# A change to a kernel

A Trainium2 kernel in Tile for eight cores. Each change is traced through the code before it is run; then its result is given, and at the end why.

## The inputs

From the reference program:

~~~python
D_MODEL = 1024
BATCH = 1
SEQ = 512
DEPTH = 2
CHUNK = 64
N_MIXERS = 4
Q_BLOCK = 128
EPS = 1e-6
SUBLN_EPS = 1e-5
NEG = -1e30
N_BUCKETS = 32
MAX_DISTANCE = 128
N_ATT_HEADS = 8
DA_HEADS = N_ATT_HEADS
DA_DIM = D_MODEL // (2 * DA_HEADS)
DA_VDIM = 2 * DA_DIM
CONV_WIDTH = 31
SA_HEADS = N_ATT_HEADS
SA_DIM = D_MODEL // SA_HEADS
SA_LATENT = 256
IDX_HEADS = 8
IDX_DIM = 64
TOPK_MAX = 256
SA_QBLOCK = 64
SA_IN = D_MODEL + SA_LATENT + IDX_HEADS * IDX_DIM + IDX_DIM + IDX_HEADS
SG_CHUNK = 128
SG_WIDTH = 2 * D_MODEL
SG_GROUPS = 8
FFN_DIM = 2816
FFN_CONV = 3
kernel_name = "hybrid_streaming_interleaved_trunk"
~~~

The reference program's inputs, by name, type and shape, before any split over the cores:

~~~text
x: bfloat16 [1, 512, 1024]
c: bfloat16 [1, 1024]
rel_table: bfloat16 [32, 8]
ada_w: bfloat16 [2, 1024, 6144]
ada_b: bfloat16 [2, 6144]
norm_g: bfloat16 [2, 2, 1024]
final_g: bfloat16 [1024]
da_w_in: bfloat16 [1, 1024, 3072]
da_lam: bfloat16 [1, 4, 64]
da_subln_g: bfloat16 [1, 128]
da_w_out: bfloat16 [1, 1024, 1024]
cv_w_pw1: bfloat16 [1, 1024, 2048]
cv_b_pw1: bfloat16 [1, 2048]
cv_w_dw: bfloat16 [1, 31, 1024]
cv_b_dw: bfloat16 [1, 1024]
cv_ln_g: bfloat16 [1, 1024]
cv_ln_b: bfloat16 [1, 1024]
cv_w_pw2: bfloat16 [1, 1024, 1024]
cv_b_pw2: bfloat16 [1, 1024]
sa_w_in: bfloat16 [0, 1024, 1864]
sa_kv_g: bfloat16 [0, 256]
sa_w_uk: bfloat16 [0, 256, 8, 128]
sa_w_uv: bfloat16 [0, 256, 8, 128]
sa_w_out: bfloat16 [0, 1024, 1024]
sg_w_in: bfloat16 [0, 1024, 4096]
sg_b_in: bfloat16 [0, 4096]
sg_ln_g: bfloat16 [0, 2048]
sg_ln_b: bfloat16 [0, 2048]
sg_w_s: bfloat16 [0, 8, 128, 128]
sg_b_s: bfloat16 [0, 8, 128]
sg_w_out: bfloat16 [0, 2048, 1024]
sg_b_out: bfloat16 [0, 1024]
ff_w_up: bfloat16 [2, 1024, 5632]
ff_w_dw: bfloat16 [2, 3, 5632]
ff_b_dw: bfloat16 [2, 5632]
ff_w_down: bfloat16 [2, 2816, 1024]
~~~

## The kernel

This version passes the check below.

~~~python
import numpy as np
import concourse.bass as bass
from concourse import mybir
BF = mybir.dt.bfloat16
F32 = mybir.dt.float32
I32 = mybir.dt.int32
F16 = mybir.dt.float16
ACTF = mybir.ActivationFunctionType
OP = mybir.AluOpType
AX = mybir.AxisListType
GROUPS = [list(range(8))]
NEG = -1e30
LAM0 = 0.2
MW = (128, 128, 96)
def input_shard_spec():
    e = ("core_a", "core_b", "hbm")
    return {
        "rel_table": (None, e),
        "ff_w_down": (None, e, None),
        "cv_w_dw": (None, None, e),
        "cv_b_dw": (None, e),
    }
def _onehot():
    rel = np.arange(-511, 129)
    n = np.abs(rel)
    large = np.full_like(n, 8)
    for i, t in enumerate((12, 16, 23, 32, 46, 64, 91)):
        large = np.where(n >= t, 9 + i, large)
    b = np.where(n < 8, n, large) + np.where(rel > 0, 16, 0)
    oh = np.zeros((32, 640), np.float32)
    oh[b, np.arange(640)] = 1.0
    return oh
RS = -5.0 / 16.0
def kernel(tc, ins, outs):
    import ml_dtypes
    nc = tc.nc
    out = outs[0]
    pid = nc.sync.partition_id()
    oh_dram = nc.inline_tensor(_onehot().astype(ml_dtypes.bfloat16), name="bucket_onehot")
    fv_dram = nc.dram_tensor("fv_scratch", [1, 640], BF)
    eng = {mybir.EngineType.PE, mybir.EngineType.Activation, mybir.EngineType.DVE, mybir.EngineType.SP, mybir.EngineType.Pool}
    with tc.sbuf_pool(name="wp", bufs=1) as wp, tc.sbuf_pool(name="work", bufs=2) as sp, \
            tc.psum_pool(name="ps", bufs=5) as pp, tc.psum_pool(name="po", bufs=1) as pop, \
            tc.psum_pool(name="pb", bufs=2) as pbp, tc.manual_schedule(engines=eng):
        def load(dst, src):
            nc.sync.dma_start(out=dst, in_=src)
        def psum():
            return pp.tile([128, 512], F32, name="ps")
        def psumb(dt=BF):
            return pbp.tile([128, 1024], dt, name="pb")
        def bc(ap, n):
            return ap.unsqueeze(2).to_broadcast([ap.shape[0], ap.shape[1], n])
        def bck(ap):
            return ap.unsqueeze(1).to_broadcast([128, 8, ap.shape[1]])
        V_AB, V_NG, NV1 = 0, 12, 44
        vrow = wp.tile([NV1, 128], BF, name="vrow")
        crow = wp.tile([8, 128], BF, name="crow")
        load(crow[:], ins["c"][0].rearrange("(k p) -> k p", p=128))
        xt = wp.tile([128, 4, 1024], BF, name="xt")
        def load_x(i):
            load(xt[:, i], ins["x"][0, 128 * i:128 * i + 128])
        load_x(0)
        load_x(1)
        ada = [wp.tile([128, 8, 3, 256], BF, name=f"ada{l}") for l in range(2)]
        def load_ada(l, jj, k0):
            load(ada[l][:, k0:k0 + 4, jj, :],
                 ins["ada_w"][l, 128 * k0:128 * k0 + 512, bass.ds(pid * 256 + 2048 * jj, 256)]
                 .rearrange("(k p) c -> p k c", p=128))
        for k0 in (0, 4):
            load_ada(0, 0, k0)
        for a in range(2):
            load(vrow[V_AB + 6 * a:V_AB + 6 * a + 6],
                 ins["ada_b"][:, :].rearrange("l (j q) -> (l j) q", j=3)[:, bass.ds(pid * 256 + 128 * a, 128)])
        tabc = wp.tile([32, 1], BF, name="tabc")
        oh = wp.tile([32, 640], BF, name="oh")
        win = wp.tile([128, 3, 8, 128], BF, name="win")
        def load_win(j, k0):
            load(win[:, j, k0:k0 + 4, :],
                 ins["da_w_in"][0, 128 * k0:128 * k0 + 512, bass.ds(pid * 128 + 1024 * j, 128)]
                 .rearrange("(k p) c -> p k c", p=128))
        load_win(0, 0)
        load(vrow[V_NG:V_NG + 32], ins["norm_g"][:, :, :].rearrange("l n (k p) -> (l n k) p", p=128))
        load(tabc[:], ins["rel_table"][:, :])
        load(oh[:], oh_dram[:, :])
        load_win(0, 4)
        load_win(1, 0)
        V_FG, V_LG, V_LB, V_PB2, V_BD, V_B1, NV2 = 0, 8, 16, 24, 32, 33, 35
        vrow2 = wp.tile([NV2, 128], BF, name="vrow2")
        sgrow = wp.tile([1, 128], BF, name="sgrow")
        lamr = wp.tile([128, 4, 64], BF, name="lamr")
        xo_row = wp.tile([64, 1024], BF, name="xo_row")
        drow = wp.tile([8, 2, 352], BF, name="drow")
        cwr = wp.tile([31, 128], BF, name="cwr")
        bm = wp.tile([128, 512], BF, name="bm")
        wout = wp.tile([128, 8, 1024], BF, name="wout")
        def load_bm():
            load(bm[:], bass.AP(fv_dram, 0, [[1, 128], [1, 512]]))
        def load_rest0():
            small = [(vrow2[V_BD:V_BD + 1], ins["cv_b_dw"][:, :]), (cwr[:], ins["cv_w_dw"][0])]
            for off, nm in ((V_FG, "final_g"), (V_LG, "cv_ln_g"), (V_LB, "cv_ln_b"), (V_PB2, "cv_b_pw2")):
                src = ins[nm][:] if nm == "final_g" else ins[nm][0]
                small.append((vrow2[off:off + 8], src.rearrange("(k p) -> k p", p=128)))
            for i in range(2):
                small.append((vrow2[V_B1 + i:V_B1 + i + 1], ins["cv_b_pw1"][:, bass.ds(pid * 128 + 1024 * i, 128)]))
            for l in range(2):
                for g in range(2):
                    small.append((drow[3 * l:3 * l + 3, g], ins["ff_w_dw"][l, :, bass.ds(pid * 352 + 2816 * g, 352)]))
                    small.append((drow[6 + l:7 + l, g], ins["ff_b_dw"][l:l + 1, bass.ds(pid * 352 + 2816 * g, 352)]))
            for jj in (1, 2):
                for k0 in (0, 4):
                    load_ada(0, jj, k0)
            for h in range(2):
                load(xo_row[32 * h:32 * h + 32], ins["x"][0, bass.ds(pid * 32 + 256 * h, 32), :])
            for r in range(8):
                load(wout[:, r], ins["da_w_out"][0, 128 * r:128 * r + 128])
            return small
        wup, wdn = [], []
        def load_ff(l):
            up = wp.tile([128, 8, 2, 352], BF, name=f"wup{l}", tag=("wup0", "wout")[l])
            dn = wp.tile([128, 3, 1024], BF, name=f"wdn{l}", tag=("wdn0", "win")[l])
            wup.append(up)
            wdn.append(dn)
            nc.vector.memset(up[0:1, 0, 0, 0:2], 0.0)
            for k in range(0, 8, 2):
                for g in range(2):
                    load(up[:, k:k + 2, g], ins["ff_w_up"][l, 128 * k:128 * k + 256, bass.ds(pid * 352 + 2816 * g, 352)]
                         .rearrange("(k p) c -> p k c", p=128))
            for m in range(3):
                load(dn[:MW[m], m], ins["ff_w_down"][l, 128 * m:128 * m + MW[m]])
        pw1 = wp.tile([128, 8, 2, 128], BF, name="pw1")
        pw2 = wp.tile([128, 8, 1024], BF, name="pw2")
        def load_rest1():
            nc.vector.memset(ada[1][0:1, 0, 0, 0:2], 0.0)
            for jj in range(3):
                for k0 in (0, 4):
                    load_ada(1, jj, k0)
            for g in range(2):
                load(pw1[:, :, g], ins["cv_w_pw1"][0, :, bass.ds(pid * 128 + 1024 * g, 128)].rearrange("(k p) c -> p k c", p=128))
        def load_pw2():
            nc.vector.memset(pw2[0:1, 0, 0:2], 0.0)
            for r in range(8):
                load(pw2[:, r], ins["cv_w_pw2"][0, 128 * r:128 * r + 128])
        warm = wp.tile([128, 256], BF, name="warm")
        nc.vector.memset(warm[:], 0.0)
        ident = wp.tile([128, 128], BF, name="ident")
        nc.gpsimd.memset(ident[:], 0.0)
        nc.gpsimd.affine_select(out=ident[:], in_=ident[:], compare_op=OP.not_equal, fill=1.0, base=0,
                                pattern=[[-1, 128]], channel_multiplier=1)
        identh = wp.tile([128, 128], F16, name="identh")
        nc.vector.tensor_copy(identh[:], ident[:])
        anti = wp.tile([128, 128], BF, name="anti")
        nc.gpsimd.memset(anti[:], 0.0)
        nc.gpsimd.affine_select(out=anti[:], in_=anti[:], compare_op=OP.not_equal, fill=1.0, base=-127,
                                pattern=[[1, 128]], channel_multiplier=1)
        ones = wp.tile([128, 128], BF, name="ones")
        nc.vector.memset(ones[:], 1.0 / 1024.0)
        e_hi = float(np.float32(1024e-6).astype(ml_dtypes.bfloat16))
        e_lo = float(np.float32(1024e-6 - e_hi).astype(ml_dtypes.bfloat16))
        epsr = wp.tile([128, 32], BF, name="epsr")
        nc.vector.memset(epsr[:], 0.0)
        nc.vector.memset(epsr[0:1, :], e_hi)
        nc.vector.memset(epsr[32:33, :], e_lo)
        def warm_pe(n):
            ps = psum()
            for _ in range(n):
                nc.tensor.matmul(ps[:, 0:256], warm[:, 0:128], warm[:], start=True, stop=True)
        warm_pe(7)
        pv = psumb()
        nc.tensor.transpose(pv[:, 0:8], crow[:], ident[:8, :8])
        cT = wp.tile([128, 8], F32, name="cT")
        nc.vector.tensor_copy(cT[:], pv[:, 0:8])
        cth = wp.tile([128, 8], F32, name="cth")
        nc.scalar.activation(cth[:], cT[:], ACTF.Tanh, scale=0.5)
        nc.vector.scalar_tensor_tensor(out=cth[:], in0=cth[:], scalar=1.0, in1=cT[:], op0=OP.add, op1=OP.mult)
        cact = wp.tile([128, 8], F16, name="cact")
        nc.vector.tensor_scalar(out=cact[:], in0=cth[:], scalar1=0.5, scalar2=None, op0=OP.mult)
        warm_pe(10)
        vT = wp.tile([128, NV1], F32, name="vT")
        def early_cols():
            pv = psumb()
            nc.tensor.transpose(pv[:, 0:NV1], vrow[:], ident[:NV1, :NV1])
            nc.vector.tensor_copy(vT[:, 0:V_NG], pv[:, 0:V_NG])
            nc.vector.tensor_scalar(out=vT[:, V_NG:NV1], in0=pv[:, V_NG:NV1], scalar1=RS, scalar2=None, op0=OP.mult)
        mods = {}
        def allgather(mine, every, pat, stream):
            with tc.collective(replica_groups=GROUPS, shared_outs=[every], sems=1, stream=stream) as cc:
                (r,) = cc.sems
                inc = cc.remote_dma_broadcast_einops(every, mine, remote_sem=r, repeat=pat)
                cc.wait_inc(r, inc, acquire=[every])
        def alltoall(mine, every, pat, stream):
            with tc.collective(replica_groups=GROUPS, shared_outs=[every], sems=1, stream=stream) as cc:
                (r,) = cc.sems
                inc = cc.remote_dma_broadcast_einops(every, mine, remote_sem=r, rearrange=pat)
                cc.wait_inc(r, inc, acquire=[every])
        def ada_part(l, jjs, tag):
            n = len(jjs)
            ps = psum()
            for i, jj in enumerate(jjs):
                for a in range(2):
                    c0 = 2 * i + a
                    for k in range(8):
                        nc.tensor.matmul(ps[:, c0:c0 + 1], ada[l][:, k, jj, 128 * a:128 * a + 128], cact[:, k:k + 1],
                                         start=(k == 0), stop=(k == 7))
            return lambda: ada_send(l, jjs, tag, ps)
        def ada_send(l, jjs, tag, ps):
            n = len(jjs)
            mine = wp.tile([128, n, 2], F32, name=f"am{tag}")
            bias = vT[:, V_AB:V_AB + 12].rearrange("p (a x) -> p x a", a=2)[:, 3 * l + jjs[0]:3 * l + jjs[0] + n]
            nc.vector.tensor_tensor(out=mine[:], in0=ps[:, 0:2 * n].rearrange("p (j c) -> p j c", c=2), in1=bias, op=OP.add)
            ev = wp.tile([128, n, 16], F32, name=f"ae{tag}")
            allgather(mine[:], ev[:].rearrange("p j (r c) -> p j r c", c=2), "R p j c -> S p j R c", "ada")
            for i, jj in enumerate(jjs):
                mods[(l, 2 * jj)] = ev[:, i, 0:8]
                mods[(l, 2 * jj + 1)] = ev[:, i, 8:16]
        def gain(l, which):
            sc = mods[(l, 1 if which == 0 else 4)]
            a = wp.tile([128, 8], F32, name=f"gain{l}{which}")
            o = V_NG + (l * 2 + which) * 8
            nc.vector.scalar_tensor_tensor(out=a[:], in0=sc, scalar=1.0, in1=vT[:, o:o + 8], op0=OP.add, op1=OP.mult)
            return a[:]
        def rsq(ms, n, fill=None):
            def go():
                if fill:
                    fill.pop(0)()
            y0 = sp.tile([128, n], F32, name=f"rs_y{n}")
            nc.vector.tensor_scalar(out=y0[:].bitcast(I32), in0=ms.bitcast(I32), scalar1=-0.5, scalar2=1597463007.0,
                                    op0=OP.mult, op1=OP.add)
            t = sp.tile([128, n], F32, name=f"rs_t{n}")
            nc.vector.tensor_tensor(out=t[:], in0=y0[:], in1=y0[:], op=OP.mult)
            go()
            nc.vector.tensor_tensor(out=t[:], in0=t[:], in1=ms, op=OP.mult)
            go()
            v = sp.tile([128, n], F32, name=f"rs_v{n}")
            nc.vector.scalar_tensor_tensor(out=v[:], in0=t[:], scalar=-4.2, in1=t[:], op0=OP.add, op1=OP.mult)
            go()
            nc.vector.scalar_tensor_tensor(out=v[:], in0=v[:], scalar=7.0, in1=t[:], op0=OP.add, op1=OP.mult)
            go()
            nc.vector.scalar_tensor_tensor(out=v[:], in0=v[:], scalar=-7.0, in1=y0[:], op0=OP.add, op1=OP.mult)
            go()
            return v
        xo = [wp.tile([128, 8, 32], F32, name=f"xo{h}") for h in range(2)]
        def new_ht(nm):
            t = [wp.tile([128, 8, 258], F16, name=f"ht{nm}{h}", tag=f"ht{h}", bufs=2) for h in range(2)]
            nc.gpsimd.memset(t[0][:, :, 0:2], 0.0)
            return t
        xsq = {}
        def x_sq_a(h):
            ssq = wp.tile([128, 2], F32, name=f"xssq{h}")
            xsq[h] = ssq
            scr = sp.tile([128, 1024], BF, name="xscr", bufs=2)
            nc.scalar.activation(scr[:], xt[:, 2 * h], ACTF.Square, accum_out=ssq[:, 0:1])
            scr2 = sp.tile([128, 1024], BF, name="xscr", bufs=2)
            nc.vector.scalar_tensor_tensor(out=scr2[:], in0=xt[:, 2 * h + 1], scalar=1.0, in1=xt[:, 2 * h + 1],
                                           op0=OP.mult, op1=OP.mult, accum_out=ssq[:, 1:2])
        def x_sq_b(h, fill=None):
            ms = wp.tile([128, 2], F32, name=f"xms{h}")
            nc.vector.tensor_scalar(out=ms[:], in0=xsq[h][:], scalar1=1.0 / 1024, scalar2=1e-6, op0=OP.mult, op1=OP.add)
            r = rsq(ms[:], 2, fill)
            dgr = wp.tile([128, 2, 128], F16, name=f"dgr{h}")
            for i in range(2):
                nc.vector.tensor_scalar(out=dgr[:, i], in0=identh[:], scalar1=r[:, i:i + 1], scalar2=None, op0=OP.mult)
            return dgr
        def x_sq(h):
            x_sq_a(h)
            return x_sq_b(h)
        def x_tr(h, dgr):
            pss = []
            for kk in range(4):
                ps = psum()
                for k in range(2):
                    for i in range(2):
                        nc.tensor.matmul(ps[:, 256 * k + 128 * i:256 * k + 128 * i + 128],
                                         xt[:, 2 * h + i, 128 * (2 * kk + k):128 * (2 * kk + k) + 128], dgr[:, i],
                                         start=True, stop=True)
                pss.append(ps)
            return pss
        def x_ev(h, pss, ht, a1, s1):
            for K in (0, 1, 2, 3, 4, 5, 6, 7):
                src = pss[K // 2][:, 256 * (K % 2):256 * (K % 2) + 256]
                dst = ht[h][:, K, 2:258]
                if K // 2 % 2 == 0:
                    nc.vector.tensor_scalar(out=dst, in0=src, scalar1=a1[:, K:K + 1], scalar2=s1[:, K:K + 1], op0=OP.mult, op1=OP.add)
                else:
                    nc.scalar.activation(dst, src, ACTF.Identity, bias=s1[:, K:K + 1], scale=a1[:, K:K + 1])
        qT = wp.tile([128, 512], F16, name="qT")
        kT = wp.tile([128, 512], F16, name="kT")
        vv = wp.tile([128, 4, 128], BF, name="vv")
        def qkv(h, ht, parts="qkv"):
            ht, o = ht[h], 2
            if "q" in parts:
                pq = psum()
                for k in range(8):
                    nc.tensor.matmul(pq[:, 0:256], win[:, 0, k], ht[:, k, o:o + 256], start=(k == 0), stop=(k == 7))
                nc.vector.tensor_scalar(out=qT[:, 256 * h:256 * h + 256], in0=pq[:, 0:256], scalar1=0.125, scalar2=None, op0=OP.mult)
            if "k" in parts:
                pk = psum()
                for k in range(8):
                    nc.tensor.matmul(pk[:, 0:256], win[:, 1, k], ht[:, k, o:o + 256], start=(k == 0), stop=(k == 7))
                nc.scalar.copy(kT[:, 256 * h:256 * h + 256], pk[:, 0:256])
            if "v" in parts:
                pvv = psum()
                for i in range(2):
                    for k in range(8):
                        nc.tensor.matmul(pvv[:, 128 * i:128 * i + 128], ht[:, k, o + 128 * i:o + 128 * i + 128], win[:, 2, k],
                                         start=(k == 0), stop=(k == 7))
                nc.scalar.copy(vv[:, 2 * h:2 * h + 2].rearrange("p a b -> p (a b)"), pvv[:, 0:256])
        oT = [wp.tile([128, 256], BF, name=f"oT{h}") for h in range(2)]
        oR = [wp.tile([128, 8, 32], BF, name=f"oR{h}") for h in range(2)]
        att = {}
        opsum = {}
        def lg(i):
            w = 128 * (i + 1)
            ps = [psum()[:, 0:w], psum()[:, 0:w]]
            for m in range(2):
                nc.tensor.matmul(ps[m], anti[:], bm[:, 384 - 128 * i:512], start=True, stop=False)
                nc.tensor.matmul(ps[m], qT[64 * m:64 * m + 64, 128 * i:128 * i + 128], kT[64 * m:64 * m + 64, 0:w],
                                 start=False, stop=True)
            sm = sp.tile([128, 2], F32, name="sm")
            nm = sp.tile([128, 2], F32, name="nm")
            es = []
            for m in range(2):
                nc.vector.tensor_reduce(out=nm[:, m:m + 1], in_=ps[m], axis=AX.X, op=OP.max, negate=True)
                e = sp.tile([128, 512], F16, name=f"e{m}")
                nc.scalar.activation(e[:, 0:w], ps[m], ACTF.Exp, bias=nm[:, m:m + 1], accum_out=sm[:, m:m + 1])
                es.append(e)
            att[i] = (es, sm)
        def sm2(i):
            w = 128 * (i + 1)
            es, sm = att[i]
            rs = sp.tile([128, 2], F32, name="rs")
            nc.vector.reciprocal(rs[:], sm[:])
            nc.vector.tensor_tensor(out=rs[:, 1:2], in0=rs[:, 1:2], in1=nlam[:], op=OP.mult)
            p1 = sp.tile([128, 512], F16, name="p1")
            nc.vector.tensor_scalar(out=p1[:, 0:w], in0=es[0][:, 0:w], scalar1=rs[:, 0:1], scalar2=None, op0=OP.mult)
            p = sp.tile([128, 512], F16, name="p")
            nc.vector.scalar_tensor_tensor(out=p[:, 0:w], in0=es[1][:, 0:w], scalar=rs[:, 1:2], in1=p1[:, 0:w],
                                           op0=OP.mult, op1=OP.add)
            att[i] = p
        def tp(i):
            h, ii = i // 2, i % 2
            w = 128 * (i + 1)
            p = att[i]
            if ii == 0:
                opsum[h] = (pop.tile([128, 512], F32, name="po"), sp.tile([128, 2], F32, name="ossq"))
            ops, ossq = opsum[h]
            pb = psumb(F16)
            for kb in range(i + 1):
                nc.tensor.transpose(pb[:, 128 * kb:128 * kb + 128], p[:, 128 * kb:128 * kb + 128], identh[:])
            pT = sp.tile([128, 512], F16, name="pT")
            nc.scalar.copy(pT[:, 0:w], pb[:, 0:w])
            for kb in range(i + 1):
                nc.tensor.matmul(ops[:, 128 * ii:128 * ii + 128], pT[:, 128 * kb:128 * kb + 128], vv[:, kb],
                                 start=(kb == 0), stop=(kb == i))
            scr = sp.tile([128, 128], BF, name="oscr")
            nc.scalar.activation(scr[:], ops[:, 128 * ii:128 * ii + 128], ACTF.Square, accum_out=ossq[:, ii:ii + 1])
        def subln(h, fill=None):
            ops, ossq = opsum[h]
            ms = sp.tile([128, 2], F32, name="oms")
            nc.vector.tensor_scalar(out=ms[:], in0=ossq[:], scalar1=1.0 / 128, scalar2=1e-5, op0=OP.mult, op1=OP.add)
            r = rsq(ms[:], 2, fill)
            on = sp.tile([128, 2, 128], F16, name="on")
            for ii in range(2):
                nc.vector.tensor_scalar(out=on[:, ii], in0=ops[:, 128 * ii:128 * ii + 128], scalar1=r[:, ii:ii + 1],
                                        scalar2=None, op0=OP.mult)
            att["on"] = on
        def o_send(h):
            on = att["on"]
            pb = psumb(F16)
            for ii in range(2):
                nc.tensor.transpose(pb[:, 128 * ii:128 * ii + 128], on[:, ii], identh[:])
            nc.vector.tensor_scalar(out=oT[h][:], in0=pb[:, 0:256], scalar1=sg8[:, 0:1], scalar2=None, op0=OP.mult)
            alltoall(oT[h][:].rearrange("p (s j) -> p s j", s=8), oR[h][:], "R p S j -> S p R j", f"s{h}")
        def proj_tok(w, rhs, g, h):
            ps = psum()
            for m in range(8):
                for r in range(8):
                    nc.tensor.matmul(ps[:, 32 * m:32 * m + 32], w[:, r, 128 * m:128 * m + 128], rhs[:, r],
                                     start=(r == 0), stop=(r == 7))
            t = sp.tile([128, 8, 32], F32, name="rt")
            nc.vector.tensor_tensor(out=t[:], in0=ps[:, 0:256].rearrange("p (m j) -> p m j", m=8), in1=bc(g, 32), op=OP.mult)
            nc.vector.tensor_tensor(out=xo[h][:], in0=xo[h][:], in1=t[:], op=OP.add)
        nst = {}
        def norm_a(h, a):
            xa = sp.tile([128, 8, 32], F32, name="xa")
            nc.gpsimd.tensor_tensor(out=xa[:], in0=xo[h][:], in1=bc(a, 32), op=OP.mult)
            sq = sp.tile([128, 8, 32], BF, name="sq")
            nc.scalar.activation(sq[:], xo[h][:], ACTF.Square)
            nst[h] = (xa, sq)
        def norm_b(h, s, name, dt=F16, fill=None):
            xa, sq = nst[h]
            ps = psum()
            nc.tensor.matmul(ps[:, 0:32], ones[:], epsr[:], start=True, stop=False)
            for k in range(8):
                nc.tensor.matmul(ps[:, 0:32], ones[:], sq[:, k], start=False, stop=(k == 7))
            r = rsq(ps[:, 0:32], 32, fill)
            dst = sp.tile([128, 8, 32], dt, name="hm")
            if s is None:
                nc.vector.tensor_tensor(out=dst[:], in0=xa[:], in1=bck(r[:]), op=OP.mult)
            else:
                nc.vector.tensor_tensor(out=xa[:], in0=xa[:], in1=bck(r[:]), op=OP.mult)
                nc.vector.tensor_tensor(out=dst[:], in0=xa[:], in1=bc(s, 32), op=OP.add)
            return dst
        def gather(h, s, ht, name, fill=None):
            hm = norm_b(h, s, name, fill=fill)
            if h == 1 and name != "B":
                nc.gpsimd.tensor_copy(ht[1][:, :, 0:2], ht[0][:, :, 256:258])
            allgather(hm[:], ht[h][:, :, 2:258].rearrange("p k (r j) -> p k r j", r=8),
                      "R p k j -> S p k R j", f"s{h}")
        dT = wp.tile([128, 6, 8], F32, name="dT")
        cvs = {}
        def up(h, l, ht, q, defer=False):
            m, g = q // 2, q % 2
            mw = MW[m]
            if q == 0:
                cvs[("hid", h)] = wp.tile([128, 3, 256], BF, name=f"hid{h}")
            ps = psum()
            for k in range(8):
                nc.tensor.matmul(ps[:mw, 0:258], wup[l][:, k, g, 128 * m:128 * m + mw], ht[h][:, k, :],
                                 start=(k == 0), stop=(k == 7))
            t = sp.tile([128, 256], F32, name=f"cvt{g}")
            nc.scalar.activation(t[:mw], ps[:mw, 2:258], ACTF.Identity, bias=dT[:mw, q, 6 + l:7 + l],
                                 scale=dT[:mw, q, 3 * l + 2:3 * l + 3])
            def f1():
                nc.vector.scalar_tensor_tensor(out=t[:mw], in0=ps[:mw, 1:257], scalar=dT[:mw, q, 3 * l + 1:3 * l + 2],
                                               in1=t[:mw], op0=OP.mult, op1=OP.add)
            def f2():
                o = sp.tile([128, 256], BF, name=f"cvo{g}")
                nc.vector.scalar_tensor_tensor(out=o[:mw], in0=ps[:mw, 0:256], scalar=dT[:mw, q, 3 * l:3 * l + 1],
                                               in1=t[:mw], op0=OP.mult, op1=OP.add)
                cvs[(h, q)] = o
            if defer:
                return [f1, f2]
            f1()
            f2()
        def silu(h, m):
            mw = MW[m]
            sg = sp.tile([128, 256], BF, name="sg")
            nc.scalar.activation(sg[:mw], cvs[(h, 2 * m)][:mw], ACTF.Silu)
            cvs[("sg", h)] = sg
        def hmul(h, m):
            mw = MW[m]
            nc.vector.tensor_tensor(out=cvs[("hid", h)][:mw, m], in0=cvs[("sg", h)][:mw], in1=cvs[(h, 2 * m + 1)][:mw], op=OP.mult)
        def down(h, l, g, part):
            hid = cvs[("hid", h)]
            if part == 0:
                cvs[("dn", h)] = [psum() for _ in range(4)]
                for m in range(8):
                    for kt in range(2):
                        nc.tensor.matmul(cvs[("dn", h)][m // 2][:, 256 * (m % 2):256 * (m % 2) + 256],
                                         wdn[l][:MW[kt], kt, 128 * m:128 * m + 128], hid[:MW[kt], kt],
                                         start=(kt == 0 and m % 2 == 0), stop=False)
                return
            pd = wp.tile([128, 8, 256], BF, name=f"pd{h}")
            for m in range(8):
                ps = cvs[("dn", h)][m // 2][:, 256 * (m % 2):256 * (m % 2) + 256]
                if m % 2 == 0:
                    for b in range(2):
                        nc.tensor.matmul(cvs[("dn", h)][m // 2][:, 256 * b:256 * b + 256], wdn[l][:MW[2], 2, 128 * (m + b):128 * (m + b) + 128],
                                         hid[:MW[2], 2], start=False, stop=(b == 1))
                dst = pd[:, m, :]
                src = ps
                if m // 2 % 2 == 0:
                    nc.vector.tensor_scalar(out=dst, in0=src, scalar1=g[:, m:m + 1], scalar2=None, op0=OP.mult)
                else:
                    nc.scalar.activation(dst, src, ACTF.Copy, scale=g[:, m:m + 1])
            rv = wp.tile([128, 8, 256], BF, name=f"rv{l}{h}", tag=f"rv{h}")
            alltoall(pd[:].rearrange("p m (s j) -> p m s j", s=8), rv[:].rearrange("p r (m j) -> p r m j", m=8), "R p m S j -> S p R m j", f"s{h}")
            cvs[("rv", h)] = rv
        def sum_rv(h, a):
            rv = cvs[("rv", h)]
            ps = psum()
            for r in range(8):
                nc.tensor.matmul(ps[:, 0:256], ident[:], rv[:, r], start=(r == 0), stop=(r == 7))
            nc.vector.tensor_tensor(out=xo[h][:], in0=ps[:, 0:256].rearrange("p (m j) -> p m j", m=8), in1=xo[h][:], op=OP.add)
            norm_a(h, a)
        def ups(h, l, ht, ms, flush=True):
            for m in ms:
                up(h, l, ht, 2 * m)
                if ("pend", h) in cvs:
                    hmul(h, cvs.pop(("pend", h)))
                up(h, l, ht, 2 * m + 1)
                silu(h, m)
                cvs[("pend", h)] = m
            if flush:
                hmul(h, cvs.pop(("pend", h)))
        gb = wp.tile([128, 542], BF, name="gb")
        cR = [wp.tile([128, 8, 32], BF, name=f"cR{h}") for h in range(2)]
        def conf_up(h, ht):
            ht, o = ht[h], 2
            pa, pg = psum(), psum()
            for k in range(8):
                nc.tensor.matmul(pg[:, 0:256], pw1[:, k, 1], ht[:, k, o:o + 256], start=(k == 0), stop=(k == 7))
            for k in range(8):
                nc.tensor.matmul(pa[:, 0:256], pw1[:, k, 0], ht[:, k, o:o + 256], start=(k == 0), stop=(k == 7))
            t = sp.tile([128, 256], F32, name="glt", tag="cvt0")
            nc.scalar.activation(t[:], pg[:, 0:256], ACTF.Tanh, bias=bgh[:, 0:1], scale=0.5)
            av = sp.tile([128, 256], F32, name="gla", tag="cvt1")
            nc.vector.tensor_scalar(out=av[:], in0=pa[:, 0:256], scalar1=vT2[:, V_B1:V_B1 + 1], scalar2=None, op0=OP.add)
            nc.vector.scalar_tensor_tensor(out=gb[:, 30 + 256 * h:286 + 256 * h], in0=t[:], scalar=1.0, in1=av[:], op0=OP.add, op1=OP.mult)
        def conv(h, t0, t1):
            if t0 == 0:
                cvs[("pc", h)] = pop.tile([128, 512], F32, name="po")
            pc = cvs[("pc", h)]
            for tap in range(t0, t1):
                nc.tensor.matmul(pc[:, 0:256], dg[:, tap], gb[:, 256 * h + tap:256 * h + tap + 256], start=(tap == 0), stop=(tap == 30))
            if t1 < 31:
                return
            cb = wp.tile([128, 256], BF, name=f"cb{h}")
            nc.vector.tensor_scalar(out=cb[:], in0=pc[:, 0:256], scalar1=vT2[:, V_BD:V_BD + 1], scalar2=None, op0=OP.add)
            alltoall(cb[:].rearrange("p (s j) -> p s j", s=8), cR[h][:], "R p S j -> S p R j", f"s{h}")
        def add_pbg(h):
            nc.vector.tensor_tensor(out=xo[h][:], in0=xo[h][:], in1=bc(pbg[:], 32), op=OP.add)
        def ln(h, fill=None):
            sq = sp.tile([128, 8, 32], BF, name="sq")
            nc.scalar.activation(sq[:], cR[h][:], ACTF.Square)
            ps = psum()
            for k in range(8):
                nc.tensor.matmul(ps[:, 0:32], ones[:], cR[h][:, k], start=(k == 0), stop=(k == 7))
            for k in range(8):
                nc.tensor.matmul(ps[:, 32:64], ones[:], sq[:, k], start=(k == 0), stop=(k == 7))
            m2 = sp.tile([128, 32], F32, name="mu")
            nc.scalar.activation(m2[:], ps[:, 0:32], ACTF.Square)
            xc = sp.tile([128, 8, 32], F32, name="xc")
            nc.vector.tensor_tensor(out=xc[:], in0=cR[h][:], in1=bck(ps[:, 0:32]), op=OP.subtract)
            xg = sp.tile([128, 8, 32], F32, name="xa")
            nc.gpsimd.tensor_tensor(out=xg[:], in0=xc[:], in1=bc(vT2[:, V_LG:V_LG + 8], 32), op=OP.mult)
            va = sp.tile([128, 32], F32, name="va")
            nc.vector.scalar_tensor_tensor(out=va[:], in0=ps[:, 32:64], scalar=1e-6, in1=m2[:], op0=OP.add, op1=OP.subtract)
            nc.vector.tensor_scalar(out=va[:], in0=va[:], scalar1=1e-6, scalar2=None, op0=OP.max)
            r = rsq(va[:], 32, fill)
            nc.vector.tensor_tensor(out=xg[:], in0=xg[:], in1=bck(r[:]), op=OP.mult)
            nc.vector.tensor_tensor(out=xg[:], in0=xg[:], in1=bc(vT2[:, V_LB:V_LB + 8], 32), op=OP.add)
            si = sp.tile([128, 8, 32], BF, name="si")
            nc.scalar.activation(si[:], xg[:], ACTF.Silu)
            cvs[("si", h)] = si
        def finish(h, fill=None):
            hf = norm_b(h, None, "f", BF, fill=fill)
            pb = psumb()
            for k in range(8):
                nc.tensor.transpose(pb[:32, 128 * k:128 * k + 128], hf[:, k], ident[:])
            fo = wp.tile([32, 1024], BF, name=f"fo{h}")
            nc.vector.tensor_copy(fo[:, 0:512], pb[:32, 0:512])
            nc.scalar.copy(fo[:, 512:1024], pb[:32, 512:1024])
            fr = wp.tile([32, 8, 1024], BF, name=f"fr{h}", tag=("pw2", "ada0")[h])
            allgather(fo[:], fr[:], "R p f -> S p R f", f"s{h}")
            nc.sync.dma_start(out=out[0, 256 * h:256 * h + 256, :].rearrange("(r j) c -> j r c", r=8), in_=fr[:])
        ht0 = new_ht("0")
        dgr0 = x_sq(0)
        early_cols()
        fps, fps2 = psum(), psum()
        nc.tensor.matmul(fps[0:1, 0:320], tabc[:], oh[:, 0:320], start=True, stop=True)
        nc.tensor.matmul(fps2[0:1, 0:320], tabc[:], oh[:, 320:640], start=True, stop=True)
        fvr = wp.tile([1, 640], BF, name="fvr")
        nc.scalar.copy(fvr[:, 0:320], fps[0:1, 0:320])
        nc.scalar.copy(fvr[:, 320:640], fps2[0:1, 0:320])
        nc.scalar.dma_start(out=fv_dram[:, :], in_=fvr[:])
        ada_part(0, [0], "00")()
        nc.vector.memset(win[0:1, 1, 4, 0:2], 0.0)
        load_win(1, 4)
        load_win(2, 0)
        load_win(2, 4)
        load_bm()
        load(lamr[:], ins["da_lam"][0].partition_broadcast(128))
        load(sgrow[:], ins["da_subln_g"][:, :])
        load_x(2)
        load_x(3)
        small = load_rest0()
        pss = x_tr(0, dgr0)
        a1 = gain(0, 0)
        s1 = mods[(0, 0)]
        x_ev(0, pss, ht0, a1, s1)
        qkv(0, ht0)
        lp = wp.tile([128, 2, 64], F32, name="lp")
        nc.vector.tensor_tensor(out=lp[:], in0=lamr[:, 0:4:2, :], in1=lamr[:, 1:4:2, :], op=OP.mult)
        ls = wp.tile([128, 2], F32, name="ls")
        nc.vector.tensor_reduce(out=ls[:], in_=lp[:], axis=AX.X, op=OP.add)
        le = wp.tile([128, 2], F32, name="le")
        nc.scalar.activation(le[:], ls[:], ACTF.Exp)
        nlam = wp.tile([128, 1], F32, name="nlam")
        nc.vector.scalar_tensor_tensor(out=nlam[:], in0=le[:, 1:2], scalar=-LAM0, in1=le[:, 0:1], op0=OP.add, op1=OP.subtract)
        psg = psumb()
        nc.tensor.transpose(psg[:, 0:1], sgrow[:], ident[:1, :1])
        sg8 = wp.tile([128, 1], F32, name="sg8")
        nc.vector.tensor_scalar(out=sg8[:], in0=psg[:, 0:1], scalar1=(1.0 - LAM0) * RS, scalar2=None, op0=OP.mult)
        nc.vector.memset(bm[64:128, 448:512], NEG)
        lg(0)
        lg(1)
        warm_pe(6)
        sm2(0)
        tp(0)
        warm_pe(3)
        sm2(1)
        tp(1)
        x_sq_a(1)
        send = ada_part(0, [1, 2], "01")
        warm_pe(8)
        subln(0, [send])
        o_send(0)
        load_ff(0)
        for a in small:
            load(*a)
        dgr1 = x_sq_b(1)
        pb = psumb()
        for k in range(8):
            nc.tensor.transpose(pb[:, 64 * k:64 * k + 64], xo_row[:, 128 * k:128 * k + 128], ident[:64, :64])
        for h in range(2):
            nc.scalar.copy(xo[h][:], pb[:, 0:512].rearrange("p (k a j) -> p a k j", k=8, a=2)[:, h])
        warm_pe(6)
        pss = x_tr(1, dgr1)
        x_ev(1, pss, ht0, a1, s1)
        g1 = mods[(0, 2)]
        a2 = gain(0, 1)
        proj_tok(wout, oR[0], g1, 0)
        norm_a(0, a2)
        qkv(1, ht0, "qk")
        htA = new_ht("A")
        gather(0, mods[(0, 3)], htA, "A")
        lg(2)
        qkv(1, ht0, "v")
        lg(3)
        sm2(2)
        warm_pe(4)
        tp(2)
        sm2(3)
        pv2 = psumb()
        nc.tensor.transpose(pv2[:, 0:NV2], vrow2[:], ident[:NV2, :NV2])
        vT2 = wp.tile([128, NV2], F32, name="vT2")
        nc.vector.tensor_scalar(out=vT2[:, 0:16], in0=pv2[:, 0:16], scalar1=RS, scalar2=None, op0=OP.mult)
        nc.vector.tensor_copy(vT2[:, 16:NV2], pv2[:, 16:NV2])
        bgh = wp.tile([128, 1], F32, name="bgh")
        nc.vector.tensor_scalar(out=bgh[:], in0=vT2[:, V_B1 + 1:V_B1 + 2], scalar1=0.5, scalar2=None, op0=OP.mult)
        pb = psumb()
        for m in range(3):
            for g in range(2):
                nc.tensor.transpose(pb[:MW[m], 8 * (2 * m + g):8 * (2 * m + g) + 8], drow[:, g, 128 * m:128 * m + MW[m]], ident[:8, :8])
        nc.vector.tensor_copy(dT[:, 0:4], pb[:, 0:32].rearrange("p (a b) -> p a b", b=8))
        nc.vector.tensor_copy(dT[:96, 4:6], pb[:96, 32:48].rearrange("p (a b) -> p a b", b=8))
        up(0, 0, htA, 0)
        tp(3)
        tsil = sp.tile([128, 2], F32, name="tsil")
        nc.scalar.activation(tsil[:], warm[:, 0:2], ACTF.Silu)
        f = up(0, 0, htA, 1, defer=True)
        subln(1, f)
        silu(0, 0)
        up(0, 0, htA, 2)
        hmul(0, 0)
        o_send(1)
        load_rest1()
        up(0, 0, htA, 3)
        silu(0, 1)
        f = up(0, 0, htA, 4, defer=True)
        proj_tok(wout, oR[1], g1, 1)
        norm_a(1, a2)
        f[0]()
        f[1]()
        hmul(0, 1)
        f = up(0, 0, htA, 5, defer=True)
        gather(1, mods[(0, 3)], htA, "A", fill=f)
        silu(0, 2)
        hmul(0, 2)
        pc = psumb()
        nc.tensor.transpose(pc[:, 0:31], cwr[:], ident[:31, :31])
        cw = wp.tile([128, 31], BF, name="cw")
        nc.vector.tensor_scalar(out=cw[:], in0=pc[:, 0:31], scalar1=0.5, scalar2=None, op0=OP.mult)
        nc.vector.memset(gb[:, 0:30], 0.0)
        dg = wp.tile([128, 31, 128], BF, name="dg", tag="xt")
        for t0 in range(0, 31, 4):
            t1 = min(31, t0 + 4)
            nc.gpsimd.tensor_tensor(out=dg[:, t0:t1], in0=ident[:].unsqueeze(1).to_broadcast([128, t1 - t0, 128]),
                                    in1=bc(cw[:, t0:t1], 128), op=OP.mult)
        g2a = mods[(0, 5)]
        down(0, 0, g2a, 0)
        down(0, 0, g2a, 1)
        ada_part(1, [0, 1, 2], "1")()
        load_pw2()
        ups(1, 0, htA, [0, 1], flush=False)
        b1 = gain(1, 0)
        b2 = gain(1, 1)
        g1b = mods[(1, 2)]
        pbg = wp.tile([128, 8], F32, name="pbg")
        nc.vector.tensor_tensor(out=pbg[:], in0=g1b, in1=vT2[:, V_PB2:V_PB2 + 8], op=OP.mult)
        htB = new_ht("B")
        def ffn_tail(l, ht, a, g, after):
            up(1, l, ht, 4)
            hmul(1, cvs.pop(("pend", 1)))
            sum_rv(0, a)
            f = up(1, l, ht, 5, defer=True)
            after([f[0], f[1], lambda: silu(1, 2), lambda: None, lambda: hmul(1, 2)])
            down(1, l, g, 0)
            down(1, l, g, 1)
        ffn_tail(0, htA, b1, g2a, lambda f: gather(0, mods[(1, 0)], htB, "B", fill=f))
        conf_up(0, htB)
        sum_rv(1, b1)
        conv(0, 0, 8)
        gather(1, mods[(1, 0)], htB, "B")
        conv(0, 8, 31)
        load_ff(1)
        conf_up(1, htB)
        add_pbg(0)
        ln(0)
        add_pbg(1)
        conv(1, 0, 16)
        proj_tok(pw2, cvs[("si", 0)], g1b, 0)
        norm_a(0, b2)
        conv(1, 16, 31)
        htC = new_ht("C")
        gather(0, mods[(1, 3)], htC, "C")
        ln(1)
        ups(0, 1, htC, [0], flush=False)
        proj_tok(pw2, cvs[("si", 1)], g1b, 1)
        norm_a(1, b2)
        f = up(0, 1, htC, 2, defer=True)
        gather(1, mods[(1, 3)], htC, "C", fill=[lambda: hmul(0, cvs.pop(("pend", 0)))] + f)
        up(0, 1, htC, 3)
        silu(0, 1)
        cvs[("pend", 0)] = 1
        ups(0, 1, htC, [2])
        fg = vT2[:, V_FG:V_FG + 8]
        g2b = mods[(1, 5)]
        down(0, 1, g2b, 0)
        down(0, 1, g2b, 1)
        ups(1, 1, htC, [0, 1], flush=False)
        ffn_tail(1, htC, fg, g2b, lambda f: finish(0, fill=f))
        sum_rv(1, fg)
        finish(1)
~~~

## The check

Each version is built for the chip and then run in the instruction-level simulator with its race detector on. The run must end, and the outputs must be finite and agree with the reference within bounds. A version can fail by a data race, a semaphore race, a deadlock, NaN or inf, wrong values, a read of memory that it has not written, or a refusal by the build. The simulator fills memory that was never written with NaN and refuses most reads of bytes that still belong to an earlier tile. Tile gives a tile its slot at its first write; tiles of one tag take their slots in the order in which the code first writes them, while other ready work may be reordered; a deadlock over slots is found when the kernel is built.

## Change 1, to the kernel above

~~~diff
--- before.py
+++ after.py
@@ -53,7 +53,8 @@
         def bck(ap):
             return ap.unsqueeze(1).to_broadcast([128, 8, ap.shape[1]])
         V_AB, V_NG, NV1 = 0, 12, 44
-        vrow = wp.tile([NV1, 128], BF, name="vrow")
+        abrow = wp.tile([12, 128], BF, name="abrow")
+        ngrow = wp.tile([32, 128], BF, name="ngrow")
         crow = wp.tile([8, 128], BF, name="crow")
         load(crow[:], ins["c"][0].rearrange("(k p) -> k p", p=128))
         xt = wp.tile([128, 4, 1024], BF, name="xt")
@@ -69,7 +70,7 @@
         for k0 in (0, 4):
             load_ada(0, 0, k0)
         for a in range(2):
-            load(vrow[V_AB + 6 * a:V_AB + 6 * a + 6],
+            load(abrow[6 * a:6 * a + 6],
                  ins["ada_b"][:, :].rearrange("l (j q) -> (l j) q", j=3)[:, bass.ds(pid * 256 + 128 * a, 128)])
         tabc = wp.tile([32, 1], BF, name="tabc")
         oh = wp.tile([32, 640], BF, name="oh")
@@ -79,7 +80,7 @@
                  ins["da_w_in"][0, 128 * k0:128 * k0 + 512, bass.ds(pid * 128 + 1024 * j, 128)]
                  .rearrange("(k p) c -> p k c", p=128))
         load_win(0, 0)
-        load(vrow[V_NG:V_NG + 32], ins["norm_g"][:, :, :].rearrange("l n (k p) -> (l n k) p", p=128))
+        load(ngrow[:], ins["norm_g"][:, :, :].rearrange("l n (k p) -> (l n k) p", p=128))
         load(tabc[:], ins["rel_table"][:, :])
         load(oh[:], oh_dram[:, :])
         load_win(0, 4)
@@ -106,13 +107,22 @@
                 for g in range(2):
                     small.append((drow[3 * l:3 * l + 3, g], ins["ff_w_dw"][l, :, bass.ds(pid * 352 + 2816 * g, 352)]))
                     small.append((drow[6 + l:7 + l, g], ins["ff_b_dw"][l:l + 1, bass.ds(pid * 352 + 2816 * g, 352)]))
+            small = small[-8:] + small[:-8]
+            def one():
+                if small:
+                    load(*small.pop(0))
             for jj in (1, 2):
                 for k0 in (0, 4):
                     load_ada(0, jj, k0)
-            for h in range(2):
-                load(xo_row[32 * h:32 * h + 32], ins["x"][0, bass.ds(pid * 32 + 256 * h, 32), :])
+                    one()
             for r in range(8):
                 load(wout[:, r], ins["da_w_out"][0, 128 * r:128 * r + 128])
+                one()
+                if r in (1, 3):
+                    h = r // 2
+                    load(xo_row[32 * h:32 * h + 32], ins["x"][0, bass.ds(pid * 32 + 256 * h, 32), :])
+            while small:
+                one()
             return small
         wup, wdn = [], []
         def load_ff(l):
@@ -134,6 +144,8 @@
             for jj in range(3):
                 for k0 in (0, 4):
                     load_ada(1, jj, k0)
+        def load_pw1():
+            nc.vector.memset(pw1[0:1, 0, 0, 0:2], 0.0)
             for g in range(2):
                 load(pw1[:, :, g], ins["cv_w_pw1"][0, :, bass.ds(pid * 128 + 1024 * g, 128)].rearrange("(k p) c -> p k c", p=128))
         def load_pw2():
@@ -176,11 +188,14 @@
         nc.vector.tensor_scalar(out=cact[:], in0=cth[:], scalar1=0.5, scalar2=None, op0=OP.mult)
         warm_pe(10)
         vT = wp.tile([128, NV1], F32, name="vT")
-        def early_cols():
+        def ab_cols():
             pv = psumb()
-            nc.tensor.transpose(pv[:, 0:NV1], vrow[:], ident[:NV1, :NV1])
-            nc.vector.tensor_copy(vT[:, 0:V_NG], pv[:, 0:V_NG])
-            nc.vector.tensor_scalar(out=vT[:, V_NG:NV1], in0=pv[:, V_NG:NV1], scalar1=RS, scalar2=None, op0=OP.mult)
+            nc.tensor.transpose(pv[:, 0:12], abrow[:], ident[:12, :12])
+            nc.vector.tensor_copy(vT[:, 0:12], pv[:, 0:12])
+        def ng_cols():
+            pv = psumb()
+            nc.tensor.transpose(pv[:, 0:32], ngrow[:], ident[:32, :32])
+            nc.vector.tensor_scalar(out=vT[:, V_NG:NV1], in0=pv[:, 0:32], scalar1=RS, scalar2=None, op0=OP.mult)
         mods = {}
         def allgather(mine, every, pat, stream):
             with tc.collective(replica_groups=GROUPS, shared_outs=[every], sems=1, stream=stream) as cc:
@@ -545,31 +560,37 @@
             allgather(fo[:], fr[:], "R p f -> S p R f", f"s{h}")
             nc.sync.dma_start(out=out[0, 256 * h:256 * h + 256, :].rearrange("(r j) c -> j r c", r=8), in_=fr[:])
         ht0 = new_ht("0")
-        dgr0 = x_sq(0)
-        early_cols()
-        fps, fps2 = psum(), psum()
+        x_sq_a(0)
+        send = ada_part(0, [0], "00")
+        dgr0 = x_sq_b(0, [ab_cols, send])
+        warm_pe(4)
+        pss = x_tr(0, dgr0)
+        nc.vector.memset(win[0:1, 1, 4, 0:2], 0.0)
+        load_win(1, 4)
+        ng_cols()
+        fps, fps2 = psum(), pop.tile([128, 512], F32, name="po")
         nc.tensor.matmul(fps[0:1, 0:320], tabc[:], oh[:, 0:320], start=True, stop=True)
         nc.tensor.matmul(fps2[0:1, 0:320], tabc[:], oh[:, 320:640], start=True, stop=True)
         fvr = wp.tile([1, 640], BF, name="fvr")
         nc.scalar.copy(fvr[:, 0:320], fps[0:1, 0:320])
         nc.scalar.copy(fvr[:, 320:640], fps2[0:1, 0:320])
         nc.scalar.dma_start(out=fv_dram[:, :], in_=fvr[:])
-        ada_part(0, [0], "00")()
-        nc.vector.memset(win[0:1, 1, 4, 0:2], 0.0)
-        load_win(1, 4)
         load_win(2, 0)
+        load_bm()
         load_win(2, 4)
-        load_bm()
         load(lamr[:], ins["da_lam"][0].partition_broadcast(128))
         load(sgrow[:], ins["da_subln_g"][:, :])
         load_x(2)
         load_x(3)
-        small = load_rest0()
-        pss = x_tr(0, dgr0)
+        load_rest0()
         a1 = gain(0, 0)
         s1 = mods[(0, 0)]
         x_ev(0, pss, ht0, a1, s1)
-        qkv(0, ht0)
+        qkv(0, ht0, "qk")
+        nc.vector.memset(bm[64:128, 448:512], NEG)
+        lg(0)
+        qkv(0, ht0, "v")
+        lg(1)
         lp = wp.tile([128, 2, 64], F32, name="lp")
         nc.vector.tensor_tensor(out=lp[:], in0=lamr[:, 0:4:2, :], in1=lamr[:, 1:4:2, :], op=OP.mult)
         ls = wp.tile([128, 2], F32, name="ls")
@@ -582,9 +603,6 @@
         nc.tensor.transpose(psg[:, 0:1], sgrow[:], ident[:1, :1])
         sg8 = wp.tile([128, 1], F32, name="sg8")
         nc.vector.tensor_scalar(out=sg8[:], in0=psg[:, 0:1], scalar1=(1.0 - LAM0) * RS, scalar2=None, op0=OP.mult)
-        nc.vector.memset(bm[64:128, 448:512], NEG)
-        lg(0)
-        lg(1)
         warm_pe(6)
         sm2(0)
         tp(0)
@@ -597,8 +615,6 @@
         subln(0, [send])
         o_send(0)
         load_ff(0)
-        for a in small:
-            load(*a)
         dgr1 = x_sq_b(1)
         pb = psumb()
         for k in range(8):
@@ -615,13 +631,10 @@
         qkv(1, ht0, "qk")
         htA = new_ht("A")
         gather(0, mods[(0, 3)], htA, "A")
+        load_rest1()
         lg(2)
         qkv(1, ht0, "v")
         lg(3)
-        sm2(2)
-        warm_pe(4)
-        tp(2)
-        sm2(3)
         pv2 = psumb()
         nc.tensor.transpose(pv2[:, 0:NV2], vrow2[:], ident[:NV2, :NV2])
         vT2 = wp.tile([128, NV2], F32, name="vT2")
@@ -635,17 +648,24 @@
                 nc.tensor.transpose(pb[:MW[m], 8 * (2 * m + g):8 * (2 * m + g) + 8], drow[:, g, 128 * m:128 * m + MW[m]], ident[:8, :8])
         nc.vector.tensor_copy(dT[:, 0:4], pb[:, 0:32].rearrange("p (a b) -> p a b", b=8))
         nc.vector.tensor_copy(dT[:96, 4:6], pb[:96, 32:48].rearrange("p (a b) -> p a b", b=8))
-        up(0, 0, htA, 0)
+        sm2(2)
+        f0 = up(0, 0, htA, 0, defer=True)
+        tp(2)
+        sm2(3)
+        f1 = up(0, 0, htA, 1, defer=True)
         tp(3)
+        for fn in f0:
+            fn()
         tsil = sp.tile([128, 2], F32, name="tsil")
         nc.scalar.activation(tsil[:], warm[:, 0:2], ACTF.Silu)
-        f = up(0, 0, htA, 1, defer=True)
-        subln(1, f)
+        subln(1, f1)
         silu(0, 0)
         up(0, 0, htA, 2)
         hmul(0, 0)
         o_send(1)
-        load_rest1()
+        load_pw1()
+        asend = ada_part(1, [0, 1, 2], "1")
+        asend()
         up(0, 0, htA, 3)
         silu(0, 1)
         f = up(0, 0, htA, 4, defer=True)
@@ -664,16 +684,16 @@
         nc.vector.tensor_scalar(out=cw[:], in0=pc[:, 0:31], scalar1=0.5, scalar2=None, op0=OP.mult)
         nc.vector.memset(gb[:, 0:30], 0.0)
         dg = wp.tile([128, 31, 128], BF, name="dg", tag="xt")
+        g2a = mods[(0, 5)]
+        down(0, 0, g2a, 0)
+        down(0, 0, g2a, 1)
+        ups(1, 0, htA, [0], flush=False)
+        load_pw2()
         for t0 in range(0, 31, 4):
             t1 = min(31, t0 + 4)
             nc.gpsimd.tensor_tensor(out=dg[:, t0:t1], in0=ident[:].unsqueeze(1).to_broadcast([128, t1 - t0, 128]),
                                     in1=bc(cw[:, t0:t1], 128), op=OP.mult)
-        g2a = mods[(0, 5)]
-        down(0, 0, g2a, 0)
-        down(0, 0, g2a, 1)
-        ada_part(1, [0, 1, 2], "1")()
-        load_pw2()
-        ups(1, 0, htA, [0, 1], flush=False)
+        ups(1, 0, htA, [1], flush=False)
         b1 = gain(1, 0)
         b2 = gain(1, 1)
         g1b = mods[(1, 2)]
~~~

### Trace

1. Hunks in order.
 - `vrow` [44,128] becomes `abrow` [12,128] and `ngrow` [32,128]; two loads are retargeted.
 - `load_rest0` interleaves `small` loads and puts the last eight (the `drow` ones) first.
 - `load_pw1` is split out of `load_rest1`.
 - `early_cols` becomes `ab_cols` and `ng_cols` (tag `pb`, `vT`).
 - The opening is reordered: `ada_part(0,[0])` goes before `x_sq_b`, `x_tr` comes early, `fps2` uses tag `po`, and `load_bm` precedes `load_win(2, 4)`.
 - `lg(0)` goes before the v part of `qkv`; `bm` memset moves up.
 - `load_rest1` moves to after gather A.
 - `sm2(2)`, `tp(2)`, `sm2(3)`, `tp(3)` interleave with deferred `up` calls (tags `ps`, `cvt*`).
 - `ada_part(1)` moves to after `o_send(1)`.
 - `dg`, `load_pw2` and `ups(1, 0, ...)` are reordered.

2. Are the split rows written whole before reading? `load(abrow[6 * a:6 * a + 6]` for a=0,1 fills rows 0-5 and 6-11. `load(ngrow[:]` fills 32 rows. The transposes use `ident[:12, :12]` and `ident[:32, :32]`, which match the row counts. `vT[:, 0:12]` and `vT[:, V_NG:NV1]` (12..44) keep the old layout, so the bias view and `gain` offsets still hold. Both PSUM outputs are BF from a BF input, as TensorE transposes require. No `vrow` use remains. The space cost is one more 256-byte row, against a rough total near 191 KiB out of 208.

3. Does `small` still load everything? It has 2+4+2+8 = 16 entries. The tail slice is the eight `drow` loads. `one()` runs 4 times in the ada loop and 8 times in the `wout` loop, leaving 4 for `while small`. `small` is rebound before `one` is defined and only popped in place, so the closure is sound. `xo_row` is loaded at r=1 (h=0) and r=3 (h=1). The removed `for a in small` therefore loses nothing.

4. Does the opening fill list work? `x_sq_b(0, [ab_cols, send])` reaches `rsq`, which calls `go` five times. The first pops `ab_cols`, the second `send`, the rest find an empty list. `ab_cols` writes `vT[:, 0:12]` before `ada_send` reads the bias. `cact` and `ada[0]` jj=0 have been produced or loaded earlier. `mods[(0, 0)]` and `mods[(0, 1)]` exist before `gain(0, 0)`, and `ng_cols` precedes it as well.

5. Can the five `ps` slots lock? First writes here run: ada T0, warm T1, x_tr T2-T5, fps T6. T5 needs the slot of T0 or of T1; T0's is freed by the DVE add in `ada_send`, emitted before `x_tr`. T6 needs the other of the two; T1 is a warm tile with no reader beyond PE. The next tile, `pq`, needs a free slot: that of `fps` is freed by its ACT copy and T2's by `x_ev` K=0,1, both emitted before `qkv`. `x_ev` waits on `gain` and the ada gather, neither of which needs a later PE write. Had `fps2` stayed in `ps`, before `x_ev` only the slot of `fps` could have served it, after its ACT copy; with `pop` it does not wait for that. No cycle.

6. Does `fps2` clash with attention in `po`, which has one buffer? Its reader is `nc.scalar.copy(fvr[:, 320:640], fps2[0:1, 0:320])`. The next `po` first write is `tp(0)`, later on PE, and the ACT copy does not depend on it. It frees in time.

7. Is `load_bm` still after its source? `nc.scalar.dma_start(out=fv_dram[:, :], in_=fvr[:])` is traced before `load_bm()`. DMA queues give no order between the two, so the order rests on the completion semaphore; Tile generates it from the access to `fv_dram`. The read spans 0..127+511 = 638, inside 640. SP waits there, but ACT's producer needs only PE `fps` and `fps2`, which need `oh` and `tabc`, both loaded earlier. `load_win(2, 4)` behind it is needed first by the v part.

8. Does `lg(0)` have its operands? It reads `qT`, `kT` 0:128 from `qkv(0, ht0, "qk")` and `bm[:, 384:512]`, after the memset of `bm[64:128, 448:512]`. `vv` is first read in `tp(0)`, after the v part. `nlam` is first read in `sm2(0)`, after its creation. `sg8` is read in `o_send(0)`, later. `lg(0)` two tiles, `pvv`, then `lg(1)` two: each slot's prior reader is emitted earlier.

9. Late attention: are the deferred tiles a lock? First writes: lg(2) two, `pvv`, lg(3) two, up q0, up q1, up q2. q0 and q1 take lg(2)'s slots, freed by its Exps. q2 takes `pvv`'s. q0's tile is held until `f0` runs after `tp(3)`; q1's until `subln(1, f1)`, whose fill pops both functions. Nothing between needs their slots. `cvt0` has two buffers: q0 and q2, with `f0` done before q2. `p` has two: i=2, 3. The `pb` tiles are each read by one copy right after.

10. Do q0's data exist? `htA[0]` comes from gather A, issued earlier; `wup[0]` from `load_ff(0)`; `dT` is copied before. `f0` sets `cvs[(0, 0)]` before `silu(0, 0)`; `f1` sets `cvs[(0, 1)]` before `hmul(0, 0)`. In `up`, the nested `f1` is local, so the outer name `f1` does not interfere. PE waits for gather A before `tp(2)`, yet gather A on every core depends only on earlier work, so cores cannot wait on one another in a ring here.

11. Is `ada_part(1)` early safe? `load_rest1()` writes all of `ada[1]` earlier. The six column groups of one bank run one after another, each finishing k=7 before the next `start`, so clearing bits harms no open group. Its slot was lg(3)'s, freed by Exp. The stream "ada" follows "01" in the same order on all cores. `allgather` takes a fresh `ev`. How the stream orders its semaphores is in code not printed.

12. `load_pw1` memset and loads cover `pw1` before `conf_up`. `dg` (tag `xt`) is first written after `x_tr(1)` and the second `x_sq_a`, and before `conv(0, 0, 8)`; `cw` precedes it, and its Pool operands are SBUF. `load_pw2` precedes `proj_tok(pw2, ...)`, and `fr0` takes that tag later.

13. Is the split `ups(1, 0, [0])`, `ups(1, 0, [1])` equal to one call? After m=0, `("pend", 1)` is 0; the second call runs q2, pops it with `hmul(1, 0)`, runs q3, then leaves pend 1. `ffn_tail` pops it. Identical.

14. Forecast: no fault found. The riskiest new access is `fps2` in the single-buffer `po`, closed by its ACT copy before `tp(0)`; next is the early "ada" collective beside s0 and s1, closed by equal order on all cores and its own `ev`. A pass is expected.

Verdict before the run: it passes the check (chance of passing: 86 in 100).

### Result

The version passed the check.

## Why change 1 passed

A near version produced NaN or inf:

~~~text
concourse.bass_interp.WorkerFailure: Worker process crashed during simulation: 1 (exit code 1), 2 (exit code 1), 3 (exit code 1), 4 (exit code 1), 5 (exit code 1), 6 (exit code 1), 7 (exit code 1), 8 (exit code 1)
Worker 1 raised bass_rust.NonfiniteError: pb_787 has 2304 nan elements, 94.73684210526315%
(The other workers' errors are in this exception's `raised`, and on stderr.)
~~~

From that version to this one:

~~~diff
--- before.py
+++ after.py
@@ -122,4 +122,6 @@
                     h = r // 2
                     load(xo_row[32 * h:32 * h + 32], ins["x"][0, bass.ds(pid * 32 + 256 * h, 32), :])
+            while small:
+                one()
             return small
         wup, wdn = [], []
~~~

The likeliest place to break is the interleaved small loads. `load_rest0()` is now called for its effects only, so every entry of `small` must be loaded inside it. The list has 16 entries, with the eight `drow` loads moved first. `one()` runs 4 times in the ada loop and 8 times in the `wout` loop. The line that keeps this right is `while small:` with `one()`, which loads the last four: `cv_ln_b` (8 rows), `cv_b_pw2` (8) and the two `cv_b_pw1` rows.

The near version lacks exactly that line, so 18 rows of `vrow2` stay unwritten. The transpose into `pv2` carries their NaN to columns 16 to 31, 33 and 34. `nc.vector.tensor_copy(vT2[:, 16:NV2], pv2[:, 16:NV2])` reads 19 columns, of which only column 32 (`cv_b_dw`) was loaded. That gives 18 x 128 = 2304 NaN of 2432 elements, or 94.74%, which matches the message; the message names only `pb_787`, so this reader is the likely one.

The deciding rule comes from the check's text: memory never written holds NaN.

The trace in hindsight. The forecast was right. Step 3 decided it: 16 entries, 12 popped in the loops, "leaving 4 for `while small`". Recounted, those four cover the 18 rows that the near version leaves as NaN. One phrase of step 9 is false: it says the `pb` tiles are each read by one copy, but `pv2` (a `tensor_scalar` and a `tensor_copy`) and the `drow` tile (two copies) have two readers each. All four reads are emitted before `tp(2)` and `tp(3)` take those slots again, so no lock follows. Step 14 put the main risk in `fps2` instead of in this drain. Step 7 (Tile ordering the hand-built `fv_dram` read), step 11 (how the "ada" stream orders its semaphores) and step 2's rough space total rested on builder code or sums not printed. The pass settles those three for the build and the simulator; the chip was not run.

To carry over. When a list of deferred loads is drained a few at a time inside other loops, count the pops against the entries, find the line that loads the remainder, and name which rows of a shared staging tile stay unwritten without it.
